# A change to a kernel

A Trainium2 kernel in raw Bass. Each change is traced through the code before it is run; then its result is given, and at the end why.

## The inputs

From the reference program:

~~~python
D_MODEL = 1024
BATCH = 1
SEQ = 512
DEPTH = 1
HEAD_DIM = 64
D_ATTN = D_MODEL // 2
D_RWKV = D_MODEL - D_ATTN
N_Q_HEADS = D_ATTN // HEAD_DIM
N_KV_HEADS = max(1, N_Q_HEADS // 4)
Q_PER_KV = N_Q_HEADS // N_KV_HEADS
D_KV = N_KV_HEADS * HEAD_DIM
WINDOW = 128
BLOCK = 128
N_BUCKETS = 32
MAX_DISTANCE = 128
N_RWKV_HEADS = D_RWKV // HEAD_DIM
LORA_DECAY = 64
LORA_ICLR = 64
LORA_GATE = 128
RWKV_COLS = 3 * D_RWKV + LORA_DECAY + LORA_ICLR + LORA_GATE
RWKV_SPLITS = (D_RWKV, 2 * D_RWKV, 3 * D_RWKV, 3 * D_RWKV + LORA_DECAY, 3 * D_RWKV + LORA_DECAY + LORA_ICLR)
D_IN = D_ATTN + 2 * D_KV + RWKV_COLS
D_FF = 4 * D_MODEL
CONV_WIDTH = 3
NORM_EPS = 1e-6
GN_EPS = 64e-5
NEG_INF = -1e30
DEPTH_2 = 2
ROT_DIM = HEAD_DIM // 4
ROPE_THETA = 500000.0
Q_BLOCK = 128
EPS = 1e-6
FOX_HEADS = D_MODEL // (2 * HEAD_DIM)
FOX_WIDTH = FOX_HEADS * HEAD_DIM
FOX_FGATE_BIAS = 3.0
DIFF_V_DIM = 2 * HEAD_DIM
DIFF_HEADS = D_MODEL // (2 * DIFF_V_DIM)
DSA_NOPE = HEAD_DIM - ROT_DIM
def setup_inputs(seed=0):
    out = dict(first_inputs(seed))
    for name, value in second_inputs(seed + 1).items():
        if name != "x":
            out[name + "_2"] = value
    return out
def setup_inputs(seed=0):
    import zlib
    import numpy as np
    out = dict(_drawn_inputs(seed))
    spreads = {}
    factors = {'norm_mix_post': 2.691,
     'norm_ffn_pre': 2.943,
     'norm_ffn_post': 3.988,
     'sinks': 4.297,
     'ln_x_g': 3.039,
     'attn_norm_2': 3.798,
     'ffn_norm_2': 4.288,
     'final_norm_2': 2.848,
     'ev_fgate_b_2': 5.496,
     'ev_lambda_q1_2': 3.653,
     'ev_lambda_k1_2': 2.684,
     'ev_subln_2': 7.25,
     'od_kv_norm_2': 8.0,
     'ffn_conv_b_2': 4.213}
    for name, (base, spread) in spreads.items():
        noise = np.random.default_rng([zlib.crc32(name.encode()), seed]).standard_normal(out[name].shape)
        drawn = base * np.exp(spread * noise) if base else spread * noise
        out[name] = __import__('jax').numpy.asarray(drawn.astype(out[name].dtype))
    for name, factor in factors.items():
        out[name] = (out[name] * factor).astype(out[name].dtype)
    return out
~~~

## The kernel

This version passes the check below. Parts that the changes do not touch are left out, as marked.

~~~python
from contextlib import ExitStack, contextmanager
import math
import numpy as np
import concourse.bass as bass
from concourse import mybir
ALU = mybir.AluOpType
ACT = mybir.ActivationFunctionType
AX = mybir.AxisListType
F32 = mybir.dt.float32
F32R = mybir.dt.float32r
P = 128
D = 1024
KD = D // P
S = 512
NT = S // P
HD = 64
NH = 8
C = 64
NCH = S // C
# ... lines 20 to 28 left out
EHALF = math.exp(-0.5)
# ... lines 30 to 90 left out
class Chain:
    def __init__(self, eng, signal, turn=None):
        self.eng, self.s, self.turn = eng, signal, turn
    def __call__(self, ins):
        self.s.by(ins)
        self.eng.wait_ge(self.s.h, self.s.n if self.turn is None else self.turn + self.s.n)
# ... lines 97 to 100 left out
def _program(nc, a, out, whole):
    names = [0]
    def sb(ctx, name, shape, dt=F32, side=None):
        names[0] += 1
        return ctx.enter_context(nc.sbuf_tensor(f"{name}_{names[0]}", shape, dt, side=side))
    here, stale, clear = [], [], []
    def sig(name, kept=False):
        names[0] += 1
        h = clear.pop() if clear and not kept else whole.enter_context(nc.semaphore(f"{name}_{names[0]}"))
        if not kept:
            here.append(h)
        return Signal(h)
# ... lines 113 to 132 left out
    cosT, sinT = sb(whole, "cosT", [P, S]), sb(whole, "sinT", [P, S])
# ... lines 134 to 162 left out
    RAW, CUT, AHEAD = 2, 4, 2
# ... lines 164 to 215 left out
    def load(sp, s):
        if s >= len(plan):
            return
        if s >= RAW:
            sp.wait_ge(w_lo.h, s - RAW + 1)
        for dst, src in plan[s](raw[s % RAW]):
            sp.dma_start(dst, src).then_inc(loaded[s % RAW].h, 16)
# ... lines 223 to 227 left out
    def split_hi(act, s):
        if s >= len(plan):
            return
        act.wait_ge(loaded[s % RAW].h, arrived[s])
        if s >= CUT:
            act.wait_ge(w_used.h, s - CUT + 1)
        n = height[s]
        w_hi.by(act.activation(whi[s % CUT][:, 0:n, :], raw[s % RAW][:, 0:n, :], ACT.Copy))
# ... lines 236 to 251 left out
    def cst_dma(sp, dst, name, signal, rows_=P):
        lo, hi = CST[name]
        sp.dma_start(dst, a["cst"][0:rows_, lo:hi]).then_inc(signal.h, 16)
    class Tables:
# ... lines 256 to 279 left out
        def act(self, act):
            act.wait_ge(self.reduced.h, 1)
            act.activation(self.sinT, self.ang, ACT.Sin).then_inc(self.sined.h, 1)
# ... lines 283 to 338 left out
    class Post:
# ... lines 340 to 356 left out
        def act(self, act):
            for k in range(KD):
                act.wait_ge(self.moved.h, k + 1)
                act.activation(self.hi[:, k, :], xT[:, k, :], ACT.Identity, scale=col(self.scale[0], self.scale[1] + k)).then_inc(self.uppered.h, 1)
# ... lines 361 to 386 left out
    class Cut:
# ... lines 388 to 390 left out
        def act(self, act):
            for k in range(self.n):
                act.activation(self.hi[:, k, :], self.src[:, k, :], ACT.Copy).then_inc(self.uppered.h, 1)
# ... lines 394 to 449 left out
        s0 = state["s"]
# ... lines 451 to 530 left out
    class HeadNorm:
# ... lines 532 to 554 left out
        def upper(self, act, k):
            act.activation(self.hi[:, k, :], self.oT[:, k, :], ACT.Copy).then_inc(self.uppered.h, 1)
        def act(self, act, s0):
# ... lines 558 to 561 left out
            for h in range(5):
                if h < 4:
# ... lines 564 to 566 left out
                    act.activation(x, x, ACT.Exp, scale=-0.5, bias=self.const[:, 1:2]).then_inc(self.rooted.h, 1)
# ... lines 568 to 572 left out
        def lower(self, dve, k):
            dve.wait_ge(self.uppered.h, k + 1)
            dve.tensor_tensor(self.lo[:, k, :], self.oT[:, k, :], self.hi[:, k, :].bitcast(F32), ALU.subtract).then_inc(self.ready.h, 1)
        def dve(self, dve):
            dve.memset(self.const[:, 0:1], EPS).then_inc(self.set.h, 1)
            dve.memset(self.const[:, 1:2], math.log(self.gain)).then_inc(self.set.h, 1)
            for h in range(4):
                dve.tensor_tensor(self.sq[:, h, :], self.oT[:, 4 + h, :], self.oT[:, 4 + h, :], ALU.mult).then_inc(self.squared.h, 1)
# ... lines 581 to 592 left out
    def project_out(oT, scale, mixed=None, make_side=None, gain=None):
        s0, n = state["s"], KD
# ... lines 595 to 597 left out
        with ExitStack() as ctx:
# ... lines 599 to 627 left out
            def _(act):
# ... lines 629 to 632 left out
                for m in range(n):
# ... lines 634 to 638 left out
                    if mixed is None:
                        act.activation(feed["hi"][:, m, :], xT[:, m, :], ACT.Identity, scale=col(scale[0], scale[1] + m)).then_inc(uppered.h, 1)
# ... lines 641 to 664 left out
    def ffn(w_up, ff, w_down, conv, first, pairs, parts, func, add, acc_to, make_lead=None, tail=None):
        hi, lo, rs, acc = feed["hi"], feed["lo"], feed["rs"], feed["acc"]
        with ExitStack() as ctx:
# ... lines 668 to 687 left out
            def hi_in_loop(act, s, i, n, turn_):
                act.wait_ge(loaded[s % RAW].h, i * (turn_ // RAW * 16) + arrived[s])
                act.wait_ge(w_used.h, i * turn_ + (s - CUT + 1))
                act.activation(whi[s % CUT][:, 0:n, :], raw[s % RAW][:, 0:n, :], ACT.Copy).then_inc(w_hi.h, 1)
            def lo_in_loop(pool, s, i, n, turn_):
                pool.wait_ge(w_hi.h, i * turn_ + (s + 1))
                lower(pool, s % RAW, s % CUT, n).then_inc(w_lo.h, 1)
# ... lines 695 to 709 left out
            def _(sp):
                def load_turns(s0, turns, turn_, src):
                    with sp.Fori(1, turns) as i:
                        for j in range(turn_):
                            sp.wait_ge(w_lo.h, i * turn_ + (s0 + j - RAW + 1))
# ... lines 715 to 762 left out
            def _(act):
                def turn(i, hold, last=False, split=True):
                    for j in range(4):
# ... lines 766 to 773 left out
                        act.activation(cb[j][:, :], bank[j][:, :], ACT.Identity,
                                       scale=conv[:, 2, bass.ds(c, 1)], bias=conv[:, 3, bass.ds(c, 1)])\
# ... lines 776 to 796 left out
                def follow(m):
                    act.wait_ge(taken.h, m + 1)
                    if tail[0] == "feed":
                        act.activation(hi[:, m, :], xT[:, m, :], ACT.Identity, scale=col(tail[1], tail[2] + m)).then_inc(uppered.h, 1)
# ... lines 801 to 823 left out
            def _(dve):
# ... lines 825 to 828 left out
                def scale(i, j):
                    dve.wait_ge(w_used.h, i * 4 + (up0 + j + 1))
                    dve.tensor_tensor(bank[j % 4][:, :], bank[j % 4][:, :], rs, ALU.mult).then_inc(scaled.h, 1)
                def turn(i, base, last=False):
# ... lines 833 to 885 left out
    def attend(units, lam=None):
# ... lines 887 to 907 left out
        def wait_weights(eng, u):
            if units[u].paired:
                eng.wait_ge(merged.h, pairs.index(u) + 1)
            else:
                eng.wait_ge(normed.h, whole_.index(u) + 1)
        with ExitStack() as ctx:
# ... lines 914 to 919 left out
            def pool_part(pool):
                for u, x in enumerate(units):
                    e, w = ex[u % 4], x.w
                    if x.sticking:
                        pool.wait_ge(scanned.h, sticks.index(u) + 1)
                        normed.by(pool.tensor_tensor(e[:, :, 0:w - 1], e[:, :, 0:w - 1], rest[u % 2][:, :, 1:w], ALU.mult))
                    elif x.paired:
                        pool.wait_ge(inved.h, softs.index(u) + 1)
# ... lines 928 to 931 left out
                    else:
                        pool.wait_ge(inved.h, softs.index(u) + 1)
# ... lines 934 to 973 left out
            def _(dve):
                chain = Chain(dve, dve_chain)
                for i in range(U + SUM):
# ... lines 977 to 998 left out
                    if 0 <= u < U:
                        x, w = units[u], units[u].w
                        if x.sticking:
                            dve.wait_ge(ready.h, u + 1)
                            if sticks.index(u) >= 2:
                                dve.wait_ge(normed.h, whole_.index(u) - 1)
# ... lines 1005 to 1012 left out
                    if 0 <= u < U and units[u].paired:
                        w, e = units[u].w, ex[u % 4]
                        dve.wait_ge(inved.h, softs.index(u) + 1)
                        dve.wait_ge(halved.h, pairs.index(u) + 1)
# ... lines 1017 to 1019 left out
            def _(act):
                if pairs:
                    act.preload_act_table_set("natural_log_exp_and_others")
                for i in range(U + COPY):
# ... lines 1024 to 1030 left out
                    if i < U:
# ... lines 1032 to 1034 left out
                        if x.sticking:
                            b0, n = 2 * (i % SETS), sticks.index(i)
# ... lines 1037 to 1040 left out
                            act.activation(sm[i % 2][:, :, 0:w], z, ACT.Sigmoid, scale=-HD ** -0.5)
                            ins = act.activation(ex[i % 4][:, :, 0:w], z, ACT.Sigmoid, scale=HD ** -0.5)
                            ready.by(ins)
                        else:
                            act.wait_ge(ready.h, i + 1)
                            for g in range(2):
# ... lines 1047 to 1053 stand in the diff
            def chunks(x):
                return x.rearrange("p (c t) -> p c t", t=C)
            kt, bt, at_ = ep, em, v
            u0, nt = v, oT
            wt = kk[:, :, :].rearrange("p t (c h n) -> p t c h n", c=2, h=4)
            HALF = 4 * HD
            with ExitStack() as c2:
                T, Tt = f[:, 0:4, :], f[:, 4:8, :]
                pm = sb(c2, "pm", [P, NT, S])
                rb = pm
                z, zn = sb(c2, "z", [P, 4, 4, HD]), sb(c2, "zn", [P, 4, HD])
# ... lines 1065 to 1076 stand in the diff
                        order += [(kind, t, l) for t in range(NT)]
                order += [(kind, t, 0) for kind in ("ak", "y", "w", "u") for t in range(NT)]
                where = {x: n for n, x in enumerate(order)}
                BY_ACT = ("turn", "t", "y", "w", "u")
                nth = [sum((x[0] in BY_ACT) == (kind in BY_ACT) for x in order[:n]) for n, (kind, *_) in enumerate(order)]
                def wait_taken(eng, n):
                    eng.wait_ge((copied if order[n][0] in BY_ACT else took).h, nth[n] + 1)
# ... lines 1084 to 1091 left out
                def side(q, hh, c):
                    return slice(q * HALF + hh // 2 * P + c * C, q * HALF + hh // 2 * P + (c + 1) * C)
                def by_parity(q, hh):
                    return slice((hh % 2 * 4 + 2 * q + hh // 2) * C, (hh % 2 * 4 + 2 * q + hh // 2 + 1) * C)
                def of_head(q, hh):
                    return slice((2 * hh + q) * HD, (2 * hh + q + 1) * HD)
                def toks(t, c):
                    return slice(t * P + c * C, t * P + c * C + C)
                def mask(i):
                    return masks[:, i, :].rearrange("p (a b n) -> p a b n", a=1, b=1).broadcast_to([P, 2, 4, C])
                def four(x):
                    return x.rearrange("p (q h n) -> p q h n", q=2, h=4)
# ... lines 1104 to 1112 stand in the diff
                    for c in range(NCH):
                        split_lo(pool, s0 + c + AHEAD)
                block = c2.enter_context(stage(pool_part))
                @block.sync
                def _(sp):
                    cst_dma(sp, masks[:, :, :].rearrange("p l n -> p (l n)"), "packed", s_in)
                    for c in range(NCH):
# ... lines 1120 to 1129 stand in the diff
                            wait_taken(pe, where["p", t, l])
                            if l == 1:
                                wait_taken(pe, where["t", t, 0])
                        elif kind == "t":
                            wait_taken(pe, where["tt", t, l] if l else where["p0", t, 0])
                        elif kind == "y":
                            wait_taken(pe, where["ak", t, 0])
                        elif kind == "u":
                            wait_taken(pe, where["y", t, 0])
                            wait_taken(pe, where["w", t, 0])
                        two = bank[2 * (n % 4)], bank[2 * (n % 4) + 1]
                        if kind == "bonus":
                            for j in range(2):
                                mm = pe.matmul(two[j], pair, cs[:, 2 * t + j, :], start=True, stop=True)
# ... lines 1144 to 1150 stand in the diff
                                    mm = pe.transpose(two[j][:, m * P:(m + 1) * P], src[:, m, b * P:(b + 1) * P], ident)
                        elif kind in ("nt", "p0"):
                            x, y = (aa, kk) if kind == "nt" else (kk, aa)
                            for q, hh, c in MIRRORED:
                                mm = pe.matmul(two[q][part(hh % 2), hh // 2 * P + c * C:hh // 2 * P + (c + 1) * C],
                                               x[part(q), hh, toks(t, c)], y[part(q), hh, toks(t, c)], start=True, stop=True)
                        elif kind == "ak":
                            for q, c, hh in CROSSED:
                                mm = pe.matmul(two[q][part(c), hh * C:(hh + 1) * C], k[part(q), hh, toks(t, c)], kk[part(q), hh, toks(t, c)],
                                               start=True, stop=True)
                        elif kind == "t":
# ... lines 1162 to 1167 left out
                        else:
                            for c, q, hh in CROSSED:
# ... lines 1170 to 1174 left out
                                elif kind == "u":
                                    mm = pe.matmul(o, Tt[part(c), t, at(q, hh)], nt[part(c), t, at(q, hh)], start=True, stop=True)
                                else:
                                    mm = pe.matmul(two[c][part(q), hh * C:(hh + 1) * C], at_[part(c), t, of_head(q, hh)], Tt[part(c), t, at(q, hh)],
# ... lines 1179 to 1185 left out
                            mm = pe.matmul(bank[3], wlo[b][:, i, :], ahi[:, i, :], start=False, stop=i == 3)
                        return mm
# ... lines 1188 to 1194 stand in the diff
                        for hh in range(4):
                            for q in range(2):
# ... lines 1197 to 1201 left out
                        for hh in range(4):
                            for q in range(2):
                                pe.matmul(bank[6 + c][part(q), hh * C:(hh + 1) * C], z[part(q), ch % 4, hh, :], r[part(q), hh, toks(t, c)],
# ... lines 1205 to 1225 left out
                        if c:
                            pe.wait_ge(rtook.h, ch + 1)
                            for n in range(0, len(CROSSED), 2):
                                for j, q, hh in CROSSED[n:n + 2]:
                                    pe.matmul(bank[6 + j][part(q), hh * C:(hh + 1) * C], vt[part(j), t, of_head(q, hh)], rb[part(j), ch % 4, at(q, hh)],
                                              start=False, stop=False, skip_group_check=True)
                                for j, q, hh in CROSSED[n:n + 2]:
                                    mm = pe.matmul(bank[6 + j][part(q), hh * C:(hh + 1) * C], u0[part(j), t, at(q, hh)], rb[part(j), ch % 4 - 1, at(q, hh)],
                                                   start=False, stop=True, skip_group_check=True)
                            mm.then_inc(summed.h, 1)
                @block.vector
# ... lines 1237 to 1246 stand in the diff
                        if kind in BY_ACT:
                            continue
                        dve.wait_ge(made.h, n + 1)
                        acc = both(n % 4)
                        if kind == "bonus":
                            ins = dve.tensor_tensor(cs[:, 2 * t:2 * t + 2, :], banks[:, 2 * (n % 4):2 * (n % 4) + 2, :], v[:, 2 * t:2 * t + 2, :], ALU.mult)
                        elif kind == "nt":
                            ins = dve.tensor_tensor(four(nt[:, t, :]), acc, mask(BEFORE), ALU.mult)
                        elif kind == "p0":
                            chain(dve.tensor_tensor(four(T[:, t, :]), acc, mask(0), ALU.mult))
                            ins = dve.tensor_tensor(four(T[:, t, :]), four(T[:, t, :]), mask(EYE), ALU.add)
                        elif kind == "p":
# ... lines 1259 to 1264 left out
                    for ch in range(NCH):
# ... lines 1266 to 1273 left out
                        if ch < NCH - 1:
                            dve.wait_ge(kv_.h, ch + 1)
                            chain(dve.tensor_tensor(zn[:, :, :], bank[2][:, 0:HALF].rearrange("p (a b) -> p a b", a=4), z[:, ch % 4, :, :], ALU.add))
                            dve.tensor_tensor(z[:, (ch + 1) % 4, :, :], zn[:, :, :],
# ... lines 1278 to 1288 stand in the diff
                        if kind not in BY_ACT:
                            continue
                        act.wait_ge(made.h, n + 1)
                        pr = n % 4
                        if kind == "turn":
# ... lines 1294 to 1303 stand in the diff
                        elif kind == "t":
                            ins = act.activation((T if l else Tt)[:, t, :], bank[2 * pr][:, :], ACT.Copy)
                        else:
                            ins = act.activation(four({"y": nt, "u": u0}[kind][:, t, :]), both(pr), ACT.Copy)
                        ins.then_inc(copied.h, 1)
                    for ch in range(NCH):
                        t, c = ch // 2, ch % 2
                        split_hi(act, s0 + ch + AHEAD)
                        act.wait_ge(w_used.h, s0 + ch + 1)
                        act.activation(f[:, ch, :], bank[3][:, :], ACT.Copy).then_inc(ftaken.h, 1)
                        if c:
                            act.wait_ge(summed.h, t + 1)
                            act.activation(oT[:, :, t * P:(t + 1) * P].rearrange("p a (c j) -> p c a j", c=2), both(3), ACT.Copy).then_inc(otk.h, 1)
                state["s"] += NCH
            with ExitStack() as c5:
# ... lines 1319 to 1328 left out
                def _(pe):
                    for m in range(4):
                        pe.matmul(bank[m][:, :], pair, oT[:, m, :], start=True, stop=True).then_inc(meaned.h, 1)
# ... lines 1332 to 1335 left out
                    for m in range(4):
                        pe.matmul(bank[m][:, :], wgu[:, m * P:(m + 1) * P], zg[:, :], start=True, stop=True).then_inc(gated.h, 1)
                @block.scalar
                def _(act):
# ... lines 1340 to 1345 left out
                    for m in range(4):
                        act.wait_ge(summed.h, m + 1)
                        chain(act.activation(sqd[:, m, :], bank[4 + m][:, :], ACT.Ln, scale=1.0 / HD, bias=eps[:, :]))
                        act.activation(sqd[:, m, :], sqd[:, m, :], ACT.Exp, scale=-0.5).then_inc(rooted.h, 1)
                @block.vector
                def _(dve):
                    chain = Chain(dve, dve_chain)
                    dve.memset(eps[:, :], GN_EPS).then_inc(set_.h, 1)
                    for m in range(4):
                        dve.wait_ge(meaned.h, m + 1)
                        dve.scalar_tensor_tensor(dd[:, m, :], bank[m][:, :], -1.0 / HD, oT[:, m, :], ALU.mult, ALU.add).then_inc(centred.h, 1)
# ... lines 1357 to 1362 left out
    class TableSide(Side):
# ... lines 1364 to 1387 left out
        def dve_after(self, dve, chain, m):
# ... lines 1389 to 1393 left out
                    dve.tensor_copy(conv2[l][:, :, :].rearrange("p t n -> p (t n)"), bank[7][:, l * 4 * n2:(l + 1) * 4 * n2])
            if m == self.ANGLES:
# ... lines 1396 to 1402 stand in the diff
        with ExitStack() as ctx:
            xin = oT.rearrange("p k s -> p (k s)").rearrange("p (t d) -> p t d", t=NT)
            shifted = r[:, :, :].rearrange("p a b -> p (a b)").rearrange("p (h x) -> p h x", h=NH)
            prow, sq = sb(ctx, "prow", [P, P]), sb(ctx, "sq", [P, 2, S])
# ... lines 1407 to 1413 stand in the diff
            pt = [sb(ctx, f"pt{i}", [P, 2, 2 * P]) for i in range(2)]
            mx = [sb(ctx, f"mx{i}", [P, 3, 2]) for i in range(2)]
            rstd = Rstd(ctx, 1, D, EPS, 3)
# ... lines 1417 to 1424 stand in the diff
            s_gain, gained, columned = sig("s_gain"), sig("gained"), sig("columned")
            s_x = [sig("s_x0"), sig("s_x1")]
            s_cst, s_q, s_t, s_f, s_row = (sig(x) for x in ("s_cst", "s_q", "s_t", "s_f", "s_row"))
            rowed, copied, packed, turned, taken, uppered, ready, squared, summed = (
                sig(x) for x in ("rowed", "copied", "packed", "turned", "taken", "uppered", "ready", "squared", "summed"))
            known, flipped_b, biased, scaled, tapped, moved = (
                sig(x) for x in ("known", "flipped_b", "biased", "scaled", "tapped", "moved"))
            vturned, vtaken, scored, masked, exped, normed, flipped, ptaken, weighed, otaken = (
                sig(x) for x in ("vturned", "vtaken", "scored", "masked", "exped", "normed", "flipped", "ptaken", "weighed", "otaken"))
            def dst(m):
# ... lines 1435 to 1442 left out
                return (r, k, v)[i // 4][:, i % 4, :] if i < 12 else (zt, zg)[i - 12][:, :]
# ... lines 1444 to 1446 left out
            at_q = [ORDER1.index(("q", p)) for p in range(PAIRS)]
            at_v = ORDER1.index("V")
# ... lines 1449 to 1452 left out
            FIRST = 3
# ... lines 1454 to 1460 stand in the diff
            def key_of(m, at):
                return m - at if at <= m < at + 4 else None
# ... lines 1463 to 1470 left out
            def pool_part(pool):
# ... lines 1472 to 1484 left out
                for m in range(LEAD + 1, n + AHEAD):
                    split_lo(pool, s0 + m)
                    i = m - 18
# ... lines 1488 to 1495 stand in the diff
                x = a["x"][0].rearrange("(t p) d -> p t d", p=P)
                sp.dma_start(cst[:, :], a["cst"][:, 0:3 * P]).then_inc(s_cst.h, 16)
                for q in range(2):
                    sp.dma_start(xin[:, :, q * 4 * P:(q + 1) * 4 * P], x[:, :, q * 4 * P:(q + 1) * 4 * P]).then_inc(s_x[q].h, 16)
# ... lines 1500 to 1508 stand in the diff
                    load(sp, s0 + m)
                    if m == RAW + 2:
# ... lines 1511 to 1631 left out
            def _(act):
# ... lines 1633 to 1641 left out
                        act.wait_ge(summed.h, kk - 2)
                    act.activation(sq[:, kk % 2, :] if kk else acc, xT[:, kk, :], ACT.Square).then_inc(squared.h, 1)
# ... lines 1644 to 1651 stand in the diff
                square(KD - 1)
                act.preload_act_table_set("sqrt_and_others")
                split_hi(act, s0 + 3)
                rstd.act(act)
                for q in range(4):
                    act.wait_ge(flipped_b.h, q + 1)
                    biased.by(act.activation(bias[:, 2 * q:2 * q + 2, :].rearrange("p h x -> p (h x)"), bank[4 + q][:, :], ACT.Copy))
# ... lines 1659 to 1661 left out
                def root(i):
                    act.wait_ge(bounded.h, i + 1)
                    chain(act.activation(roots[i % 2][:, :], roots[i % 2][:, :], ACT.Ln))
                    act.activation(roots[i % 2][:, :], roots[i % 2][:, :], ACT.Exp, scale=-0.5).then_inc(rooted.h, 1)
                for m in range(n):
# ... lines 1667 to 1671 left out
                    for u in starting(m):
# ... lines 1673 to 1677 left out
                        for g in range(2):
                            ins = act.activation(ex[u % 2][:, g, c0:2 * P + 1], sm[u % 2][:, g, c0:2 * P + 1], ACT.Exp, bias=mx[u % 2][:, 0, g:g + 1],
                                                 scale=-1.0, accum_out=mx[u % 2][:, 1, g:g + 1])
# ... lines 1681 to 1694 left out
                    if m == AT_Z + 1:
                        act.wait_ge(moved.h, AT_Z + 1)
                        act.activation(zt[0:HD, :], zt[0:HD, :], ACT.Tanh).then_inc(tanhed.h, 1)
                    if m == AT_Z + 2:
                        act.wait_ge(moved.h, AT_Z + 2)
                        act.activation(zg[:, :], zg[:, :], ACT.Tanh, scale=0.5).then_inc(zgated.h, 1)
                    if m - 1 in AT_K:
                        i = AT_K.index(m - 1)
                        act.wait_ge(moved.h, m)
                        act.activation(unit_k[:, i, :], k[:, i, :], ACT.Identity, scale=col("k_k", i)).then_inc(keyed.h, 1)
                    i, h = low_rank(m)
                    if i is not None:
# ... lines 1707 to 1709 left out
                        act.activation(aa[:, i, :] if h else rated[:, :], bank[3][:, :], ACT.Tanh, scale=0.5,
                                       bias=halved[:, 4 * h + i:4 * h + i + 1]).then_inc(ratesof.h, 1)
                    i = key_of(m, KSQUARE)
                    if i is not None:
                        act.wait_ge(keyed.h, i + 1)
# ... lines 1715 to 1718 left out
                        act.activation(sq[:, i % 2, :], unit_k[:, i, :], ACT.Square).then_inc(ksquared.h, 1)
                    if m == RANK + 8:
                        act.preload_act_table_set("natural_log_exp_and_others")
# ... lines 1722 to 1734 stand in the diff
                dve.wait_ge(gained.h, 1)
                dve.tensor_copy(pcol[:, 0:KD], bank[2][:, 0:KD]).then_inc(taken.h, 1)
# ... lines 1737 to 1759 left out
                def unit_key(i):
                    dve.wait_ge(rooted.h, i + 1)
                    chain(dve.scalar_tensor_tensor(unit_k[:, i, :], unit_k[:, i, :], -1.0, roots[i % 2][:, :], ALU.mult, ALU.mult))
                    chain(dve.scalar_tensor_tensor(aa[:, i, :], aa[:, i, :], -1.0, unit_k[:, i, :], ALU.mult, ALU.mult))
                for m in range(n):
# ... lines 1765 to 1795 left out
                    if MIX <= m < MIX + 8 and (m - MIX) % 2 == 0:
# ... lines 1797 to 1801 left out
                        scanned.by(dve.tensor_tensor_scan(decay[:, i, :], inside[:, :], rated[:, :], 0.0, ALU.mult, ALU.add))
                        chain(dve.tensor_scalar(aa[:, i, :], aa[:, i, :], 0.5, 0.5, ALU.mult, ALU.add))
                        chain(dve.tensor_scalar(mixin[:, :], aa[:, i, :], -1.0, col("k_a", i), ALU.add, ALU.mult))
                        dve.wait_ge(keyed.h, i + 1)
                        chain(dve.scalar_tensor_tensor(k[:, i, :], mixin[:, :], 1.0, k[:, i, :], ALU.add, ALU.mult))
                    if m == AT_Z + 4:
                        dve.wait_ge(zgated.h, 1)
                        chain(dve.tensor_scalar(zg[:, :], zg[:, :], 0.5, 0.5, ALU.mult, ALU.add))
                    if m in BONUS:
# ... lines 1811 to 1829 stand in the diff
        def __init__(self, ctx, af, av, bv, rotated, vta, vtb, forget, mask, lam, lam_init, cosT, sinT):
            self.af, self.av, self.bv, self.rotated, self.vta, self.vtb = af, av, bv, rotated, vta, vtb
            self.forget, self.mask, self.lam, self.lam_init = forget, mask, lam, lam_init
            self.rot = Rotate(ctx, cosT, sinT)
# ... lines 1834 to 1838 left out
            self.got, self.made, self.did, self.summed, self.exped, self.filled, self.emptied = (
                sig(n) for n in ("got", "made", "did", "summed", "exped", "filled", "emptied"))
# ... lines 1841 to 1846 left out
        def act(self, act, m):
            if m == self.OPENS:
                chain = Chain(act, act_chain)
                act.wait_ge(self.summed.h, 1)
                act.activation(self.sm[:, :], self.sm[:, :], ACT.Exp).then_inc(self.exped.h, 1)
# ... lines 1852 to 1948 left out
    class Indexer(Side):
# ... lines 1950 to 1986 left out
        def pe(self, pe, free, m):
            if m == 1:
                pe.wait_ge(self.clipped.h, len(self.order))
# ... lines 1990 to 2002 left out
        def dve(self, dve, chain, free):
# ... lines 2004 to 2017 left out
            dve.wait_ge(self.added.h, len(self.order))
# ... lines 2019 to 2054 left out
    def odd_mixer(cosT, sinT, oT):
        with ExitStack() as ctx:
            sq_, sk_, sv_ = (sb(ctx, n, [P, 4, S]) for n in ("sq", "sk", "sv"))
            own = sb(ctx, "own", [P, P])
            with ExitStack() as ds:
# ... lines 2060 to 2076 left out
                dk, dv, vt = sb(ds, "dk", [P, 4, S]), sb(ds, "dv", [P, NT, 4, P]), sb(ds, "vt", [P, NT, 4, P])
                with ExitStack() as c1:
                    made, keyed, flipped = sig("made"), sig("keyed"), sig("flipped")
                    block = c1.enter_context(stage())
                    @block.tensor
                    def _(pe):
# ... lines 2083 to 2088 left out
                        for t in range(NT):
                            pe.wait_ge(keyed.h, t + 1)
# ... lines 2091 to 2094 left out
                    def _(dve):
                        for m in range(4):
                            dve.wait_ge(made.h, m + 1)
                            dve.tensor_copy(dk[:, m, :], bank[m][:, :]).then_inc(keyed.h, 1)
                        dve.wait_ge(keyed.h, 4)
# ... lines 2100 to 2123 left out
    def final():
        with ExitStack() as ctx:
# ... lines 2126 to 2141 left out
            def _(act):
                rs_.act(act)
                act.wait_ge(rs_.inverted.h, 1)
                for n in range(0, 2 * NT, 2):
                    act.wait_ge(turned.h, n + 1)
                    act.activation(res[:, n // NT, n % NT, :], bank[n][:, :], ACT.Identity, scale=rs_.st[:, 2, n % NT:n % NT + 1]).then_inc(copied[0].h, 1)
# ... lines 2148 to 2163 left out
    def layer_one():
        open_feed()
        with ExitStack() as st:
            oT = sb(st, "oT", [P, KD, S])
            with ExitStack() as rw:
# ... lines 2169 to 2180 stand in the diff
    def layers():
        f = layer_one()
# ... lines 2183 to 2186 left out
        for layer in range(2):
            with ExitStack() as at:
                oT = sb(at, "oT", [P, KD, S])
                gain = even_mixer(cosT, sinT, oT, f) if layer == 0 else odd_mixer(cosT, sinT, oT)
# ... lines 2191 to 2216 left out
~~~

## The check

Each version is built for the chip and then run in the instruction-level simulator with its race detector on. The run must end, and the outputs must be finite and agree with the reference within bounds. A version can fail by a data race, a semaphore race, a deadlock, NaN or inf, wrong values, a read of memory that it has not written, or a refusal by the build. The simulator fills memory that was never written with NaN and refuses most reads of bytes that still belong to an earlier tile.

## Change 1, to the kernel above

~~~diff
--- before.py
+++ after.py
@@ -1047,7 +1047,7 @@
                                 ins = act.activation(ex[i % 4][:, g, 0:w], sm[i % 2][:, g, 0:w], ACT.Exp, bias=mx[i % 4][:, 0, g:g + 1], scale=-1.0,
                                                      accum_out=mx[i % 4][:, 1, g:g + 1])
                             exped.by(ins)
-    def rwkv(r, k, v, zg, aa, kk, decay, cs, pc, oT, attended, f):
+    def rwkv(r, k, v, zg, aa, kk, cs, pc, grow, shrink, oT, attended, f):
         with ExitStack() as ctx:
             ep, em, vt = (sb(ctx, n, [P, 4, S]) for n in ("ep", "em", "vt"))
             masks = sb(ctx, "masks", [P, 10, C])
@@ -1065,12 +1065,12 @@
                 ahi, alo = (sb(c2, n, [P, 4, S], F32R, "right") for n in ("ahi", "alo"))
                 s0 = state["s"]
                 made, took, copied, uppered, lowered = (sig(n) for n in ("made", "took", "copied", "uppered", "lowered"))
-                s_in, expd, keyed = sig("s_in"), sig("expd"), sig("keyed")
+                s_in, keyed = sig("s_in"), sig("keyed")
                 read, u_done, kv_, z_done, produced, rtook, summed, otk, ftaken, decayed = (
                     sig(n) for n in ("read", "u_done", "kv", "z_done", "produced", "rtook", "summed", "otk", "ftaken", "decayed"))
                 order = [(kind, t, 0) for kind in ("nt", "p0") for t in range(NT)]
-                order += [("turn", 0, 0), ("turn", 1, 0), ("bonus", 0, 0), ("bonus", 1, 0), ("turn", 6, 0), ("turn", 7, 0)]
-                order += [("t", t, 0) for t in range(NT)]
+                order = [("bonus", 0, 0), ("bonus", 1, 0)] + order[:4] + [("turn", 0, 0), ("turn", 1, 0)] + order[4:]
+                order += [("turn", 6, 0), ("turn", 7, 0)] + [("t", t, 0) for t in range(NT)]
                 order += [("turn", x, 0) for x in (4, 5, 2, 3)]
                 for l in range(1, LEVELS):
                     for kind in ("p", "tt", "t") if l < LEVELS - 1 else ("p", "tt"):
@@ -1104,9 +1104,10 @@
                 def both(pr):
                     return banks[:, 2 * pr:2 * pr + 2, 0:HALF].rearrange("p q (h n) -> p q h n", h=4)
                 def pool_part(pool):
-                    pool.wait_ge(expd.h, 4)
-                    pool.tensor_tensor(k[:, 2:4, :], k[:, 2:4, :], em[:, 2:4, :], ALU.mult).then_inc(decayed.h, 1)
-                    pool.tensor_tensor(r[:, 2:4, :], r[:, 2:4, :], ep[:, 2:4, :], ALU.mult).then_inc(decayed.h, 1)
+                    for x, by in ((k, grow), (r, shrink)):
+                        for i in (2, 3):
+                            pool.tensor_tensor(x[:, i, :], x[:, i, :], by[i % 2][:, :], ALU.mult).then_inc(decayed.h, 1)
+                    wait_taken(pool, where["t", 0, 0])
                     for kk_ in range(4):
                         pool.wait_ge(uppered.h, kk_ + 1)
                         pool.tensor_tensor(alo[:, kk_, :], attended[:, kk_, :], ahi[:, kk_, :].bitcast(F32), ALU.subtract).then_inc(lowered.h, 1)
@@ -1120,10 +1121,11 @@
                         load(sp, s0 + LOADED + c)
                 @block.tensor
                 def _(pe):
-                    pe.wait_ge(keyed.h, 2)
                     for n, (kind, t, l) in enumerate(order):
                         if n >= 4:
                             wait_taken(pe, n - 4)
+                        if n == where["nt", 0, 0]:
+                            pe.wait_ge(keyed.h, 2)
                         if kind == "p":
                             wait_taken(pe, where["p0" if l == 1 else "t", t, l - 1])
                         elif kind == "tt":
@@ -1144,7 +1146,7 @@
                         elif kind == "turn":
                             src = (v, k, aa, kk)[t // 2]
                             if t == 2:
-                                pe.wait_ge(decayed.h, 1)
+                                pe.wait_ge(decayed.h, 2)
                             for j in range(2):
                                 b = t % 2 * 2 + j
                                 for m in range(4):
@@ -1188,7 +1190,7 @@
                     for n in range(len(order) - 4, len(order)):
                         wait_taken(pe, n)
                     pe.wait_ge(lowered.h, 4)
-                    pe.wait_ge(decayed.h, 2)
+                    pe.wait_ge(decayed.h, 4)
                     for ch in range(NCH):
                         t, c = ch // 2, ch % 2
                         pe.wait_ge(z_done.h, ch + 1)
@@ -1237,10 +1239,9 @@
                 def _(dve):
                     chain = Chain(dve, dve_chain)
                     for i in (2, 3):
-                        dve.wait_ge(expd.h, 2 * i - 2)
                         later = chunks(kk[:, i, :])[:, :, 1:C]
-                        dve.tensor_tensor(later, later, chunks(ep[:, i, :])[:, :, 0:C - 1], ALU.mult)
-                        dve.tensor_tensor(aa[:, i, :], aa[:, i, :], em[:, i, :], ALU.mult).then_inc(keyed.h, 1)
+                        dve.tensor_tensor(later, later, chunks(shrink[i % 2][:, :])[:, :, 0:C - 1], ALU.mult)
+                        dve.tensor_tensor(aa[:, i, :], aa[:, i, :], grow[i % 2][:, :], ALU.mult).then_inc(keyed.h, 1)
                     dve.memset(z[:, 0, :, :], 0.0).then_inc(z_done.h, 1)
                     dve.wait_ge(s_in.h, 16)
                     for n, (kind, t, l) in enumerate(order):
@@ -1278,11 +1279,6 @@
                                               pc[:, :, ch:ch + 1].broadcast_to([P, 4, HD]), ALU.mult).then_inc(z_done.h, 1)
                 @block.scalar
                 def _(act):
-                    for i in (2, 3):
-                        act.activation(ep[:, i, :], decay[:, i, :], ACT.Exp, scale=-EHALF).then_inc(expd.h, 1)
-                        act.activation(em[:, i, :], decay[:, i, :], ACT.Exp, scale=EHALF).then_inc(expd.h, 1)
-                    act.wait_ge(expd.h, 3)
-                    act.activation(pc[:, 2:4, :], ep[:, 2:4, :].rearrange("p i (c t) -> p i c t", t=C)[:, :, :, C - 1], ACT.Copy).then_inc(expd.h, 1)
                     for kk_ in range(4):
                         act.activation(ahi[:, kk_, :], attended[:, kk_, :], ACT.Copy).then_inc(uppered.h, 1)
                     for n, (kind, t, l) in enumerate(order):
@@ -1294,10 +1290,6 @@
                             b = t % 2 * 2
                             if t == 6:
                                 wait_taken(act, where["bonus", 1, 0])
-                            elif t == 4:
-                                act.wait_ge(decayed.h, 1)
-                            elif t == 2:
-                                act.wait_ge(decayed.h, 2)
                             ins = act.activation((vt, kt, bt, at_)[t // 2][:, b:b + 2, :], banks[:, 2 * pr:2 * pr + 2, :], ACT.Copy)
                         elif kind == "w":
                             ins = act.activation(wt[:, t, :, :, :], both(pr), ACT.Copy)
@@ -1396,7 +1388,7 @@
                 self.tables.dve(dve, chain)
             if m == self.ANGLES + 3:
                 self.tables.last_dve(dve, chain)
-    def first_stage(oT, r, k, v, zt, zg, aa, unit_k, decay, cs, pc):
+    def first_stage(oT, r, k, v, zt, zg, aa, unit_k, decay, cs, pc, vT, grow, shrink):
         s0, n, LEAD = state["s"], len(ORDER1), 2
         UNITS, PAIRS, TURNS = 4 * NT, 4, 3
         hi, lo, rs, acc = feed["hi"], feed["lo"], feed["rs"], feed["acc"]
@@ -1407,7 +1399,7 @@
             table, hot, row = sb(ctx, "table", [BUCKETS + 1, NH]), sb(ctx, "hot", [BUCKETS + 1, RLEN]), sb(ctx, "row", [NH, RLEN])
             flip, bias = sb(ctx, "flip", [P, P]), sb(ctx, "bias", [P, NH, 2 * P])
             sinks, nsinks, keepmix = sb(ctx, "sinks", [P, NH]), sb(ctx, "nsinks", [P, NH]), sb(ctx, "keepmix", [P, 14])
-            kd, vT, vt = sb(ctx, "kd", [P, S]), sb(ctx, "vT", [P, S]), sb(ctx, "vt", [P, NT, P])
+            kd, vt = sb(ctx, "kd", [P, S]), sb(ctx, "vt", [P, NT, P])
             qT = cs
             sm = [sb(ctx, f"sm{i}", [P, 2, 2 * P + 1]) for i in range(2)]
             ex = [sb(ctx, f"ex{i}", [P, 2, 2 * P + 1]) for i in range(2)]
@@ -1417,8 +1409,7 @@
             lora, inside, rated = cosT, sinT, vT
             halved, mixin, roots = sb(ctx, "halved", [P, 8]), sb(ctx, "mixin", [P, S]), sb(ctx, "roots", [P, S])
             roots = [roots, mixin]
-            ep, em = (cosT, vT), (sinT, zt)
-            zgated, bonused, expd = sig("zgated"), sig("bonused"), sig("expd")
+            zgated, bonused, expd, pooled, decayed = (sig(x) for x in ("zgated", "bonused", "expd", "pooled", "decayed"))
             s_l, tanhed, ranked, ratesof, scanned, keyed, ksquared, ksummed, bounded, rooted = (
                 sig(x) for x in ("s_l", "tanhed", "ranked", "rates", "scanned", "keyed", "ksquared", "ksummed", "bounded", "rooted"))
             s_p = sig("s_p", True)
@@ -1454,7 +1445,7 @@
             AT_Z = ORDER1.index(("p", 12))
             AT_K = [ORDER1.index(("p", 4 + i)) for i in range(4)]
             RANK, MIX, KSQUARE, KSUM = 6, 8, 13, 14
-            BONUS, EXPS = (13, 14, 16, 18), 15
+            BONUS, EXPS, UNITE = (13, 14, 16, 18), (15, 16, 18, 19), KSUM + 2
             AT_R = [ORDER1.index(("p", i)) for i in range(4)]
             def low_rank(m):
                 return divmod(m - RANK, 2) if RANK <= m < RANK + 8 else (None, None)
@@ -1488,8 +1479,8 @@
                     if i in (0, 1):
                         pool.wait_ge(expd.h, 2 * i + 2)
                         pool.wait_ge(bonused.h, i + 1)
-                        pool.tensor_tensor(k[:, i, :], k[:, i, :], em[i][:, :], ALU.mult)
-                        pool.tensor_tensor(r[:, i, :], r[:, i, :], ep[i][:, :], ALU.mult)
+                        pool.tensor_tensor(k[:, i, :], k[:, i, :], grow[i][:, :], ALU.mult)
+                        pool.tensor_tensor(r[:, i, :], r[:, i, :], shrink[i][:, :], ALU.mult).then_inc(pooled.h, 1)
             block = ctx.enter_context(stage(pool_part))
             @block.sync
             def _(sp):
@@ -1500,9 +1491,9 @@
                     load(sp, s0 + q)
                 cst_dma(sp, flip[:, :], "flip", s_f)
                 sp.dma_start(sinks[:, :], a["sinks"][0:1, :].broadcast_to([P, NH])).then_inc(s_f.h, 16)
+                load(sp, s0 + RAW)
                 sp.wait_ge(copied.h, 1)
                 sp.dma_start(scratch[:, :], row[:, :]).then_inc(s_row.h, 16)
-                load(sp, s0 + RAW)
                 sp.wait_ge(s_row.h, 16)
                 sp.dma_start(shifted, bass.AP(tensor=scratch.tensor, offset=0, ap=[[1, P], [RLEN, NH], [1, 2 * P]])).then_inc(s_row.h, 16)
                 for m in range(RAW + 1, n + LOADED):
@@ -1644,8 +1635,8 @@
                 for kk in range(KD):
                     act.wait_ge(taken.h, kk + 2)
                     act.activation(hi[:, kk, :], xT[:, kk, :], ACT.Identity, scale=col("norm_mix_pre", kk)).then_inc(uppered.h, 1)
-                    if kk in (0, 3, 6):
-                        split_hi(act, s0 + kk // 3)
+                    if kk in (0, 2, 6):
+                        split_hi(act, s0 + (kk + 1) // 3)
                     if kk >= 2:
                         square(kk - 2)
                 square(KD - 2)
@@ -1722,13 +1713,16 @@
                     i = key_of(m, KSUM + 1)
                     if i is not None:
                         root(i)
-                    i = m - EXPS
-                    if i in (0, 1):
+                    if m in EXPS:
+                        i = EXPS.index(m)
                         act.wait_ge(scanned.h, 4)
-                        act.activation(ep[i][:, :], decay[:, i, :], ACT.Exp, scale=-EHALF).then_inc(expd.h, 1)
-                        act.activation(em[i][:, :], decay[:, i, :], ACT.Exp, scale=EHALF).then_inc(expd.h, 1)
+                        if i >= 2:
+                            act.wait_ge(pooled.h, i - 1)
+                            act.wait_ge(decayed.h, i - 1)
+                        act.activation(shrink[i % 2][:, :], decay[:, i, :], ACT.Exp, scale=-EHALF).then_inc(expd.h, 1)
+                        act.activation(grow[i % 2][:, :], decay[:, i, :], ACT.Exp, scale=EHALF).then_inc(expd.h, 1)
                         act.wait_ge(expd.h, 2 * i + 1)
-                        act.activation(pc[:, i, :], ep[i][:, :].rearrange("p (c t) -> p c t", t=C)[:, :, C - 1], ACT.Copy)
+                        act.activation(pc[:, i, :], shrink[i % 2][:, :].rearrange("p (c t) -> p c t", t=C)[:, :, C - 1], ACT.Copy)
             @block.vector
             def _(dve):
                 chain = Chain(dve, dve_chain)
@@ -1811,19 +1805,19 @@
                         i = BONUS.index(m)
                         dve.wait_ge(moved.h, AT_R[i] + 1)
                         dve.scalar_tensor_tensor(cs[:, i, :], r[:, i, :], col("r_k", i), k[:, i, :], ALU.mult, ALU.mult).then_inc(bonused.h, 1)
+                    i = key_of(m, UNITE)
+                    if i is not None:
+                        unit_key(i)
+                    i = m - UNITE - 1
+                    if i in (0, 1):
+                        dve.wait_ge(expd.h, 2 * i + 2)
+                        later = unit_k[:, i, :].rearrange("p (c t) -> p c t", t=C)[:, :, 1:C]
+                        chain(dve.tensor_tensor(later, later, shrink[i][:, :].rearrange("p (c t) -> p c t", t=C)[:, :, 0:C - 1], ALU.mult))
+                        dve.tensor_tensor(aa[:, i, :], aa[:, i, :], grow[i][:, :], ALU.mult).then_inc(decayed.h, 1)
                     i = key_of(m, KSUM)
                     if i is not None:
                         dve.wait_ge(ksummed.h, i + 1)
                         bounded.by(dve.tensor_scalar(roots[i % 2][:, :], bank[3][:, :], 1e-24, None, ALU.max))
-                    i = key_of(m, KSUM + 1)
-                    if i is not None:
-                        unit_key(i)
-                    i = m - EXPS - 1
-                    if i in (0, 1):
-                        dve.wait_ge(expd.h, 2 * i + 2)
-                        later = unit_k[:, i, :].rearrange("p (c t) -> p c t", t=C)[:, :, 1:C]
-                        chain(dve.tensor_tensor(later, later, ep[i][:, :].rearrange("p (c t) -> p c t", t=C)[:, :, 0:C - 1], ALU.mult))
-                        chain(dve.tensor_tensor(aa[:, i, :], aa[:, i, :], em[i][:, :], ALU.mult))
         state["s"] += n
     class EvenSide(Side):
         OPENS, PICKS, TURNS_A, TURNS_B = 6, 7, 11, 17
@@ -2169,12 +2163,13 @@
                 r, k, v = (sb(rw, n, [P, 4, S]) for n in "rkv")
                 zt, zg = sb(rw, "zt", [P, S]), sb(rw, "zg", [P, S])
                 aa, kk = sb(rw, "aa", [P, 4, S]), sb(rw, "kk", [P, 4, S])
-                cs, pc = sb(rw, "cs", [P, 4, S]), sb(rw, "pc", [P, 4, NCH])
+                cs, pc, vT = sb(rw, "cs", [P, 4, S]), sb(rw, "pc", [P, 4, NCH]), sb(rw, "vT", [P, S])
                 decay = oT[:, 4:8, :]
-                first_stage(oT, r, k, v, zt, zg, aa, kk, decay, cs, pc)
+                grow, shrink = (sinT, zt), (cosT, vT)
+                first_stage(oT, r, k, v, zt, zg, aa, kk, decay, cs, pc, vT, grow, shrink)
                 close_feed()
                 f = sb(held, "f", [P, KD, S], F32, "right")
-                rwkv(r, k, v, zg, aa, kk, decay, cs, pc, oT[:, 4:8, :], oT[:, 0:4, :], f)
+                rwkv(r, k, v, zg, aa, kk, cs, pc, grow, shrink, oT[:, 4:8, :], oT[:, 0:4, :], f)
             open_feed()
             project_out(oT, None, f, TableSide)
         return f
~~~

### Trace

1. The diff, hunk by hunk.
 - `rwkv` takes `grow, shrink` in place of `decay`.
 - `expd` leaves `rwkv`. `order` is reshuffled so that the bonuses come first.
 - Pool multiplies k and r per slice (4 increments of `decayed`), then waits for `("t",0,0)`.
 - PE waits `keyed` at `nt,0,0` only, `decayed` 2 at turn 2, and `decayed` 4 after the order loop.
 - DVE's key products read `shrink`/`grow`.
 - ACT loses its exponentials and two turn waits.
 - `first_stage` receives `vT`, `grow`, `shrink`; it gains `pooled`, `decayed`, `EXPS=(15,16,18,19)` and `UNITE=16`.
 - `load(sp, s0 + RAW)` moves ahead of the `copied` wait, and split 1 moves from kk=3 to kk=2.
 - DVE's `unit_key` moves one turn later and ahead of `bounded`.
 - `layer_one` owns `vT`; `grow=(sinT, zt)`, `shrink=(cosT, vT)`.

2. Does m=19 exist? The projection width is D_IN = 512+256+1536+256 = 2560, which is 20 blocks of 128. So n should be 20 and m runs 0..19, although the ORDER1 line is left out. `EXPS` index 3 and `key_of(19, 16)=3` are both met. All four slices of `pc`, `unit_k` and the exponentials are reached.

3. The roots buffers, `roots[i % 2]`.
 - DVE: m=14 bounded(0) into slot 0; m=15 bounded(1) into slot 1; m=16 unit_key(0) reads slot 0, then bounded(2) writes slot 0; m=17 unit_key(1), then bounded(3); m=18 unit_key(2); m=19 unit_key(3).
 - Is slot 0 overwritten before its reader? The reader now comes first in the turn, and its `chain(...)` waits for completion, so no.
 - Slot 1 is `mixin`, last used by the MIX turn m=14, whose k update is chained before m=15.
 - ACT's root(i) runs at m=15+i after `bounded` i+1, so unit_key(i) at m=16+i waits on a root from the previous ACT turn. No cycle arises.

4. The first exponentials. ACT m=15 (i=0) writes cosT and sinT; m=16 (i=1) writes vT and zt. Their last users before that are `lora`, `inside`, `rated`, and zt as low-rank operand. `scanned` ≥ 4 covers the scans of `inside` and `rated`. Low rank ends at m=13, and the last scan needs the rates that ACT makes from that PE result in `bank[3]`, so PE's reads of lora and zt are behind it too. Both pairs are therefore free.

5. Reuse of the pairs, the riskiest new access. ACT m=18 (i=2) overwrites cosT and sinT.
 - Readers of pair 0: Pool's k and r products (m=18), DVE's `later` and `aa` products (m=17), ACT's own pc copy (m=15).
 - Pool increments `pooled` on the r product only. The Trainium skill's GPSIMD page says each core starts N+1 after its share of N, and completion needs all eight cores. So the r product's completion implies that the k product's shares are finished as well.
 - DVE chains `later`, then the aa product increments `decayed`. ACT waits `pooled` ≥ 1 and `decayed` ≥ 1. For i=3 it needs 2 and 2, which are pair 1's readers.
 - The pc copy is ACT's own: for i=2, ACT's hi half 18 at m=16 comes after the copy of m=15, and Pool's split_lo(18) waits for that half before `pooled` 1, so the `pooled` wait covers the copy too; for i=3 the same holds with half 19 at m=17 and `pooled` 2.

 Every cross-engine reader has its wait.

6. Can those waits deadlock? For `pooled` 1, Pool needs split_lo(18), `expd` ≥ 2 (ACT m=15) and `bonused` ≥ 1 (DVE m=13). For `pooled` 2 it needs split_lo(19), `expd` ≥ 4 (ACT m=16), `bonused` 2 (m=14). Splits run AHEAD=2, so the hi halves 18 and 19 would be issued at ACT m=16 and 17; that ACT line is left out. `decayed` 1 needs DVE m=17: unit_key(1) on root(1) from ACT m=16. `decayed` 2 needs DVE m=18: unit_key(2) on root(2), ACT m=17. All of these precede the ACT turn that waits, so no loop closes.

7. `expd` counts: two per i, 8 in all. ACT's wait at 2i+1 is shrink's completion, before pc reads it. Pool's and DVE's 2i+2 is grow's completion. Single incrementing engine, so no other increment can meet the wait.

8. Sync reorder. `load(s0+RAW)` waits `w_lo` ≥ s0+1, that is split_lo(0), which needs ACT's split_hi(0) at kk=0. That needs `taken` ≥ 2, fed by x whose DMAs are issued earlier. Could those depend on the scratch row DMA now behind it? ACT waits `flipped_b` only after all squares and split_hi(3), later than kk=0. Pool's opening lines are left out; nothing printed makes split_lo(0) wait on the row. The new split numbers are (0+1)//3=0, (2+1)//3=1, (6+1)//3=2, the same three, with loads 0 and 1 already issued.

9. `rwkv` order by hand: n=0,1 bonus; 2..5 nt; 6,7 turn 0,1; 8..11 p0; 12,13 turn 6,7; 14..17 t; 18..21 turn 4,5,2,3.
 - Bonus needs `cs`, `pair` and v, all from before this stage; DVE drains it after its key products. nt at n=2 waits `keyed` ≥ 2.
 - PE at n waits for n-4: n=6 on nt0, n=12 on p0 0. Turn 6 writes `at_`, which is v; ACT waits for bonus 1, and PE's turns 0 and 1 of v are finished before their copies.
 - `nt` is oT, the storage of `decay`; decay's last reads are now in first_stage, so the earlier stage is what separates them.

10. Removed waits. ACT's `decayed` 1 and 2 guarded bt=em and kt=ep, which Pool used to read. Pool now reads grow and shrink, and no printed line reads ep or em before the turn copies fill them. The waits lost their object.

11. Pool's four increments: k2, k3, r2, r3. PE's turn 2 at `decayed` ≥ 2 has k complete; ak comes later in PE order. r is read after `decayed` ≥ 4. Pool's wait for t0 needs nothing from Pool: turns 4, 5, 2, 3 follow t0, and `lowered` is awaited after the loop.

12. DVE's key products: `later` and `aa` are distinct buffers, i=2 uses pair 0 and i=3 pair 1, matching EXPS i=2,3. Shapes [P,8,63] agree. All new operands are SBUF, legal for Pool and DVE.

13. Space: first_stage is unchanged in total; `rwkv` keeps 2 KiB more (vT is 512×4 bytes). The total cannot be formed from the printed allocations. Two more semaphores appear in first_stage, one fewer in `rwkv`.

14. Weighing: no fault was found. The riskiest access is the second exponentials overwriting cosT/sinT and vT/zt, closed by `act.wait_ge(pooled.h, i - 1)` and `act.wait_ge(decayed.h, i - 1)`. Residual doubt lies in the 2 KiB growth and lines left out. The forecast is that the version should pass.

Verdict before the run: it passes the check (chance of passing: 84 in 100).

### Result

The version passed the check. It also gave the right result on a Trainium2 chip.

## Why change 1 passed

A near version failed with a data race:

~~~text
RaceCondition: Single-core race (core 0)
READ(roots_69) without proper synchronization with prior op WRITE(roots_69) which is DVE instruction #200, but this READ is only synchronized with DVE instructions through #196.
Prior Instruction I-1698 : DVE TensorScalarPtr wait:S[ksummed_82]>=3 out=[dt.float32@roots_69_set:[[512, 128], [1, 512]]] in=[dt.float32@banks_set+1536:[[4096, 128], [1, 512]], 0.000000000000000000000001] op0=AluOpType.max reverse0=False op1=AluOpType.bypass reverse1=False apply_transpose=False is_tensor_scalar_addr=False is_scalar_tensor_tensor=False is_tensor_tensor_scan=False negate_second_output=False  update:S[bounded_83]++1
[cut]
~~~

From that version to this one:

~~~diff
--- before.py
+++ after.py
@@ -1806,8 +1806,4 @@
                         dve.wait_ge(moved.h, AT_R[i] + 1)
                         dve.scalar_tensor_tensor(cs[:, i, :], r[:, i, :], col("r_k", i), k[:, i, :], ALU.mult, ALU.mult).then_inc(bonused.h, 1)
-                    i = key_of(m, KSUM)
-                    if i is not None:
-                        dve.wait_ge(ksummed.h, i + 1)
-                        bounded.by(dve.tensor_scalar(roots[i % 2][:, :], bank[3][:, :], 1e-24, None, ALU.max))
                     i = key_of(m, UNITE)
                     if i is not None:
@@ -1819,4 +1815,8 @@
                         chain(dve.tensor_tensor(later, later, shrink[i][:, :].rearrange("p (c t) -> p c t", t=C)[:, :, 0:C - 1], ALU.mult))
                         dve.tensor_tensor(aa[:, i, :], aa[:, i, :], grow[i][:, :], ALU.mult).then_inc(decayed.h, 1)
+                    i = key_of(m, KSUM)
+                    if i is not None:
+                        dve.wait_ge(ksummed.h, i + 1)
+                        bounded.by(dve.tensor_scalar(roots[i % 2][:, :], bank[3][:, :], 1e-24, None, ALU.max))
         state["s"] += n
     class EvenSide(Side):
~~~

The closest place is `roots[i % 2]` in DVE's loop. The change delays `unit_key` from `KSUM + 1` to `UNITE = KSUM + 2`. At m=16, `unit_key(0)` therefore reads slot 0 in the same turn in which `bounded(2)` refills slot 0; m=17 repeats this for key 1 and slot 1.

The new text puts `unit_key(i)` first, and its `chain(...)` waits for completion before `bounded.by(dve.tensor_scalar(roots[i % 2][:, :], ...))` is issued. The earlier kernel had `bounded` first, but with `KSUM + 1` the two met in one turn on opposite slots.

The near version puts `bounded` first with the new `UNITE`. Its message names the write as the `AluOpType.max` with `wait:S[ksummed_82]>=3`, which is `bounded(2)` into `roots_69`, slot 0. The reader is not named; it is likely `unit_key(0)`, whose `rooted.h` wait covers only earlier DVE work. Beyond the race, that order could give key 0 the data of key 2.

The rule, that a slot's last reader must finish before its refill, comes from the code's two-slot indexing. The message shows that the read had no wait covering the DVE write, but its printed part does not give the reader's engine. If the reader is `unit_key(0)`, this is a read after a write on one engine, and the Trainium skill's VectorE page says that such a pair needs a wait.

The reused exponential pairs are held by `act.wait_ge(pooled.h, i - 1)` and `act.wait_ge(decayed.h, i - 1)`; dropping those is not run.

The trace in hindsight. Step 3 decided it: it put `unit_key(0)` and `bounded(2)` at m=16 on slot 0 and closed the overwrite with the reader's place and its `chain(...)`. Step 14 ranked the exponential pairs as the riskiest access; the near run broke at the roots slots instead, which step 3 had closed. Step 6 rested on the left-out ACT split line, step 8 on Pool's left-out opening lines, and step 13 on a space total that cannot be formed. The pass settles that the build fits the added 2 KiB and that none of those waits deadlocks in the simulator.

To carry over. When a consumer of a two-slot buffer is delayed by one loop turn, recompute which slot the producer fills in that turn. If it is the same slot, check that the consumer comes first in the text and is waited on before the refill.
